# A change to a kernel

A Trainium2 kernel in raw Bass. Each change is traced through the code before it is run; then its result is given, and at the end why.

## The inputs

From the reference program:

~~~python
D_MODEL = 1024
BATCH = 1
SEQ = 512
DEPTH = 1
DEC_BATCH = 1
DEC_SEQ = 2048
PAST_LEN = 128
GRID_W = 64
GLA_HEADS = 4
GLA_DK = 64
GLA_DV = 128
GLA_LOWRANK = 16
GLA_TAU = 16.0
GLA_CHUNK = 64
NA_HEADS = 8
NA_DH = 64
NA_WIN_R = 8
NA_WIN_C = 16
NA_QBLOCK_C = 16
NA_BAND_C = 32
MIX_W = GLA_HEADS * GLA_DV + NA_HEADS * NA_DH
D_FF = 2816
CONV_W = 3
LN_EPS = 1e-5
RMS_EPS = 1e-6
DEEPNORM_ALPHA = (2.0 * DEPTH) ** 0.25
DEEPNORM_BETA = (8.0 * DEPTH) ** -0.25
IN_SIZES = (GLA_HEADS * GLA_DK, GLA_HEADS * GLA_DK, GLA_HEADS * GLA_DV, GLA_HEADS * GLA_DV,
            2 * GLA_LOWRANK, NA_HEADS * NA_DH, NA_HEADS * NA_DH, NA_HEADS * NA_DH)
IN_W = sum(IN_SIZES)
kernel_name = 'hymba_gla_natten_deepnorm_encoder'
_drawn_inputs = setup_inputs
def setup_inputs(seed: int = 0) -> dict:
    key = jax.random.key(seed)
    ks = jax.random.split(key, 24)
    nrm = lambda k, shape, scale: jax.random.normal(k, shape, jnp.float32) * scale
    gain = lambda k, shape: 1.0 + 0.02 * jax.random.normal(k, shape, jnp.float32)
    return {
        'x_prompt': nrm(ks[0], (BATCH, SEQ, D_MODEL), 1.0),
        'x_sample': nrm(ks[1], (DEC_BATCH, DEC_SEQ, D_MODEL), 1.0),
        'ln_in_g': gain(ks[2], (D_MODEL,)),
        'ln_in_b': nrm(ks[3], (D_MODEL,), 0.02),
        'w_in': nrm(ks[4], (DEPTH, D_MODEL, IN_W), D_MODEL ** -0.5),
        'gla_gate_w_fwd': nrm(ks[5], (DEPTH, GLA_LOWRANK, GLA_HEADS * GLA_DK), GLA_LOWRANK ** -0.5),
        'gla_gate_b_fwd': nrm(ks[6], (DEPTH, GLA_HEADS * GLA_DK), 0.1),
        'gla_gate_w_bwd': nrm(ks[7], (DEPTH, GLA_LOWRANK, GLA_HEADS * GLA_DK), GLA_LOWRANK ** -0.5),
        'gla_gate_b_bwd': nrm(ks[8], (DEPTH, GLA_HEADS * GLA_DK), 0.1),
        'gla_norm_g': gain(ks[9], (DEPTH, GLA_DV)),
        'na_rpb': nrm(ks[10], (DEPTH, NA_HEADS, 2 * NA_WIN_R - 1, 2 * NA_WIN_C - 1), 0.1),
        'w_out': nrm(ks[11], (DEPTH, MIX_W, D_MODEL), DEEPNORM_BETA * MIX_W ** -0.5),
        'ln1_g': gain(ks[12], (DEPTH, D_MODEL)),
        'ln1_b': nrm(ks[13], (DEPTH, D_MODEL), 0.02),
        'w_up': nrm(ks[14], (DEPTH, D_MODEL, 2 * D_FF), D_MODEL ** -0.5),
        'conv_w': nrm(ks[15], (DEPTH, CONV_W, 2 * D_FF), CONV_W ** -0.5),
        'conv_b': nrm(ks[16], (DEPTH, 2 * D_FF), 0.02),
        'w_down': nrm(ks[17], (DEPTH, D_FF, D_MODEL), DEEPNORM_BETA * D_FF ** -0.5),
        'ln2_g': gain(ks[18], (DEPTH, D_MODEL)),
        'ln2_b': nrm(ks[19], (DEPTH, D_MODEL), 0.02),
    }
def setup_inputs(seed=0):
    import zlib
    import numpy as np
    out = dict(_drawn_inputs(seed))
    spreads = {}
    factors = {'gla_gate_w_fwd': 3.559,
     'gla_gate_b_fwd': 8.0,
     'gla_gate_w_bwd': 3.74,
     'gla_gate_b_bwd': 8.0,
     'gla_norm_g': 8.0,
     'na_rpb': 8.0,
     'ln1_g': 2.77,
     'conv_b': 6.759,
     'ln2_g': 8.43,
     'ln2_b': 8.253,
     'ln1_b': 6.307}
    for name, (base, spread) in spreads.items():
        noise = np.random.default_rng([zlib.crc32(name.encode()), seed]).standard_normal(out[name].shape)
        drawn = base * np.exp(spread * noise) if base else spread * noise
        out[name] = __import__('jax').numpy.asarray(drawn.astype(out[name].dtype))
    for name, factor in factors.items():
        out[name] = (out[name] * factor).astype(out[name].dtype)
    return out
~~~

## The kernel

This version passes the check below. Parts that the changes do not touch are left out, as marked.

~~~python
from contextlib import ExitStack
import concourse.bass as bass
from concourse import mybir
import numpy as np
ALU = mybir.AluOpType
ACT = mybir.ActivationFunctionType
F32 = mybir.dt.float32
F32R = mybir.dt.float32r
I32 = mybir.dt.int32
AX_X = mybir.AxisListType.X
P = 128
D = 1024
KC = D // P
T_PROMPT, T_SAMPLE = 512, 2048
TOK = T_PROMPT + T_SAMPLE
BLK = 512
NBLK = TOK // BLK
TPB = BLK // P
# ... lines 19 to 24 left out
FC = D_FF // P
LN_EPS, RMS_EPS = 1e-5, 1e-6
ALPHA = 2.0 ** 0.25
# ... lines 28 to 39 left out
def three_pass(pe, out, lhs, rhs, first, last, skip=False):
# ... lines 41 to 45 left out
    def __init__(self, nc, ctx, stage, cleared=False):
        self.nc, self.ctx, self.stage, self.cleared = nc, ctx, stage, cleared
        self.sems = []
    def sb(self, name, shape, dt=F32):
        return self.ctx.enter_context(self.nc.sbuf_tensor(f"{self.stage}_{name}", shape, dt))
    def ps(self, name, shape, dt=F32):
        return self.ctx.enter_context(self.nc.psum_tensor(f"{self.stage}_{name}", shape, dt))
    def sem(self, name):
        if self.cleared:
            return self.nc.alloc_semaphore(name=f"{self.stage}_{name}")
        self.sems.append(self.ctx.enter_context(self.nc.semaphore(f"{self.stage}_{name}")))
        return self.sems[-1]
# ... lines 58 to 74 left out
SEQS = ((0, T_PROMPT // CHUNK), (T_PROMPT // CHUNK, NCHUNK))
CPB = BLK // CHUNK
IN_AT = {0: [45, 53, 61, 69, 77], 1: [49, 57, 65, 73, 81], 2: [109, 113, 117, 121, 125], 3: [129, 133, 137, 141, 145]}
OUT_AT = {0: [96, 99, 102, 105, 108], 1: [112, 116, 120, 124, 128], 2: [144, 148, 152, 155, 158],
          3: [160, 163, 166, 169, 172]}
TAIL = 4
def project_gla(nc, x, ln_g, ln_b, w_pass, w_lr, w_gate, b_gate, norm_g, ident_in, causal_in,
                rpb_pad, xln, xt_s, qk_s, lr_s, kq_s, tok_v, tok_g, tok_nv, rpb_rep, mix_hi, mix_lo):
    ins = sorted(((h, b) for h in range(GLA_H) for b in range(NBLK)), key=lambda hb: IN_AT[hb[0]][hb[1]])
# ... lines 84 to 116 left out
    with nc.cleanup_on_exit(), ExitStack() as ctx:
        st = Store(nc, ctx, "front", cleared=True)
# ... lines 119 to 129 left out
        stats, agg = st.sb("stats", [P, TILES, 2, 6]), st.sb("agg", [P, TILES, 2])
        std, rstd = (st.sb(n, [P, TILES]) for n in ("std", "rstd"))
        eps, rms_eps = st.sb("eps", [P, 1]), st.sb("rms_eps", [P, 1])
# ... lines 133 to 152 left out
        acc = st.ps("acc", [P, UNITS, BLK])
        bank = st.ps("bank", [P, 4, BLK])
        ps_z, ps_k, ps_u = bank[:, 0, :], bank[:, 1, :], bank[:, 2:4, :]
        ps_f, ps_b, ps_o, ps_w = (bank[:, i, :] for i in range(4))
        consts_in, gains_in, consts_set = st.sem("consts_in"), st.sem("gains_in"), st.sem("consts_set")
# ... lines 158 to 402 left out
            def root(T):
                act.wait_ge(measured, 2 * (T + 1))
                act.activation(std[:, T % TILES:T % TILES + 1], agg[:, T % TILES, 1:2], ACT.Sqrt,
                               bias=eps[:, 0:1]).then_inc(rooted, 1)
            def split(m):
                act.wait_ge(w_in[m % RAWS], 16 * (m // RAWS + 1))
                w_place_free(act, m)
                act.activation(w[:, m % WRING, 0, :], raw[:, m % RAWS, :], ACT.Copy).then_inc(w_hi, 1)
# ... lines 411 to 419 left out
            def evict(n, u):
                blk = n // KC
                if u < UNITS - 1:
                    act.wait_ge(acc_done, blk * (UNITS - 1) + u + 1)
                else:
                    act.wait_ge(stepped, n + 1)
                need(act, out_stored[u], 16 * stored_by(blk))
                if blk in VG_BLOCKS:
                    act.activation(out[:, u, VG_W:], acc[:, u, VG_W:], ACT.Silu).then_inc(gated, 1)
                else:
                    act.activation(out[:, u, :], acc[:, u, :], ACT.Copy).then_inc(copied[u], 1)
# ... lines 431 to 533 left out
        def _(dve):
            def measure(T):
                s = T % TILES
                dve.wait_ge(x_in[s], 16 * (T // TILES + 1))
                for half in range(2):
                    ins_ = dve.bn_stats(stats[:, s, half, :], region[:, s, half * BLK:(half + 1) * BLK])
                ins_.then_inc(measured, 1)
                dve.wait_ge(measured, 2 * T + 1)
                dve.bn_aggr(agg[:, s, :], stats[:, s].rearrange("p h s -> p (h s)")).then_inc(measured, 1)
# ... lines 543 to 552 left out
            def split(m):
                dve.wait_ge(w_hi, m + 1)
                dve.tensor_tensor(w[:, m % WRING, 1, :], raw[:, m % RAWS, :], w[:, m % WRING, 0, :].bitcast(F32),
                                  ALU.subtract).then_inc(w_lo, 1)
# ... lines 557 to 564 left out
            def evict(n, u):
                blk = n // KC
                if blk in VG_BLOCKS:
                    dve.wait_ge(gated, VG_BLOCKS.index(blk) * UNITS + u + 1)
                else:
                    dve.wait_ge(acc_done, blk * (UNITS - 1) + u + 1)
                need(dve, out_stored[u], 16 * stored_by(blk))
                width = VG_W if blk in VG_BLOCKS else BLK
                dve.tensor_copy(out[:, u, 0:width], acc[:, u, 0:width]).then_inc(copied[u], 1)
# ... lines 574 to 656 left out
            for n in range(-1, STEPS):
# ... lines 658 to 668 left out
                if p == 0:
                    if n + TURN_AHEAD < PER_PASS:
                        slice_lo(n + TURN_AHEAD)
                    if b + 1 < NBLK and kc < TPB:
                        T = (b + 1) * TPB + kc
# ... lines 674 to 838 left out
ROWS_U = BLK // GRID_W
# ... lines 840 to 842 left out
BIAS_ROWS, BIAS_COLS = 16, 48
# ... lines 844 to 848 left out
TABLE_ROWS = 48
# ... lines 850 to 852 left out
PARTS = ((8, 4, 12, 4), (20, 0, 16, 12), (36, 0, 12, 16), (0, 4, 8, 20))
# ... lines 854 to 857 left out
N_WRING, N_XRING, N_AHEAD, N_S = 12, 8, 6, 4
# ... lines 859 to 870 left out
def natten(nc, xt_s, w_pair, tok_v, rpb_rep, col_mask, row_mask, ident_in, mix_hi, mix_lo):
# ... lines 872 to 878 left out
    with nc.cleanup_on_exit(), ExitStack() as ctx:
        st = Store(nc, ctx, "near", cleared=True)
        ident = st.sb("ident", [P, P])
        cmask, rmask = st.sb("cmask", [P, 3, BAND]), st.sb("rmask", [P, TABLE_ROWS])
        bias = st.sb("bias", [P, 2, BIAS_ROWS, BIAS_COLS])
        table = st.sb("table", [P, 2, 3, TABLE_ROWS, BAND])
# ... lines 885 to 895 left out
        acc = st.ps("acc", [P, 3, BLK])
# ... lines 897 to 899 left out
        consts_in, bias_in = st.sem("consts_in"), st.sem("bias_in")
# ... lines 901 to 1018 left out
            def split(m):
                act.wait_ge(w_in[m % RAWS], 16 * (m // RAWS + 1))
                w_place_free(act, m)
                act.activation(w[:, m % N_WRING, 0, 0:P], raw[:, m % RAWS, 0:P], ACT.Copy, scale=DH ** -0.5)
                act.activation(w[:, m % N_WRING, 0, P:], raw[:, m % RAWS, P:], ACT.Copy).then_inc(w_hi, 1)
            def evict(n):
                B, b = n // KC, where(n)[1]
                act.wait_ge(acc_done, B + 1)
                act.activation(q[:, 0, b, :].rearrange("p (b a c) -> p a b c", b=NQB, c=QB_C),
                               acc[:, (2 * B) % 3, :].rearrange("p (a b c) -> p a b c", b=NQB, c=QB_C), ACT.Copy).then_inc(qk_hi, 1)
                act.wait_ge(stepped, n + 1)
                act.activation(k[:, 0, b * BLK:(b + 1) * BLK], acc[:, (2 * B + 1) % 3, :], ACT.Copy).then_inc(qk_hi, 1)
# ... lines 1031 to 1061 left out
            def split(m):
                dve.wait_ge(w_hi, m + 1)
                hi = w[:, m % N_WRING, 0, :].bitcast(F32)
                dve.scalar_tensor_tensor(w[:, m % N_WRING, 1, 0:P], raw[:, m % RAWS, 0:P], DH ** -0.5, hi[:, 0:P],
                                         ALU.mult, ALU.subtract)
                dve.tensor_tensor(w[:, m % N_WRING, 1, P:], raw[:, m % RAWS, P:], hi[:, P:], ALU.subtract).then_inc(w_lo, 1)
            def evict(n):
                B, b = n // KC, where(n)[1]
                dve.wait_ge(qk_hi, 2 * B + 1)
                order = "p (b a c) -> p a b c"
                dve.tensor_tensor(q[:, 1, b, :].rearrange(order, b=NQB, c=QB_C),
                                  acc[:, (2 * B) % 3, :].rearrange("p (a b c) -> p a b c", b=NQB, c=QB_C),
                                  q[:, 0, b, :].bitcast(F32).rearrange(order, b=NQB, c=QB_C), ALU.subtract).then_inc(qk_lo, 1)
                dve.wait_ge(qk_hi, 2 * B + 2)
                dve.tensor_tensor(k[:, 1, b * BLK:(b + 1) * BLK], acc[:, (2 * B + 1) % 3, :],
                                  k[:, 0, b * BLK:(b + 1) * BLK].bitcast(F32), ALU.subtract).then_inc(qk_lo, 1)
# ... lines 1078 to 1125 left out
        def _(pe):
# ... lines 1127 to 1155 left out
            def turn(j):
                groups = UNITS_NA[jobs[j][1]][1]
                if j == 0:
                    pe.wait_ge(consts_in, 48)
                for side in range(2):
                    pe.wait_ge(p_done, 2 * j + side + 1)
                    need(pe, pt_dve if side else pt_act, j)
                    for g in range(groups):
                        mm = pe.transpose(ps_t[:, side, g * P:(g + 1) * P], s[:, j % N_S, side, g * P:(g + 1) * P], ident[:])
                    mm.then_inc(t_done, 1)
            def weigh_values(j):
# ... lines 1167 to 1177 left out
                for g in range(groups):
                    for side in range(2):
                        mm = pe.matmul(ps_o[half_of(side), cb * P:(cb + 1) * P], v[:, first + g, cb, half_of(side)],
# ... lines 1181 to 1191 left out
HALF = D // 2
EDGE = 2
NBANK = 4
NW = 4
NRAW = 2
NGK = KC
GK_AHEAD = 6
UNITS_UP = 2 * FC
# ... lines 1200 to 1205 stand in the diff
    for b in range(NBLK):
        table += [(UP, b, u) for u in range(UNITS_UP)]
        if b + 1 < NBLK:
            table += [(MIX, b + 1, j) for j in range(SLOTS_MIX)]
        table += [(DOWN, b, j) for j in range(SLOTS_DOWN)]
    return table
def trunk(nc, xln, mix_hi, mix_lo, w_out, w_up, w_down, wo_s, wu_s, wd_s, conv, ln1_g, ln1_b, ln2_g, ln2_b, ident_in,
          x1, y_all):
    table = slot_table()
    place = {key: n for n, key in enumerate(table)}
    fresh = [b == 0 for _, b, _ in table]
# ... lines 1217 to 1227 left out
    with ExitStack() as ctx:
        st = Store(nc, ctx, "trunk")
# ... lines 1230 to 1237 left out
        gain1, shift1 = st.sb("gain1", [P, D]), st.sb("shift1", [P, D])
        gain2, shift2 = st.sb("gain2", [P, D]), st.sb("shift2", [P, D])
        cw = st.sb("cw", [P, FC, 2, 4])
        ident = st.sb("ident", [P, P])
        carry = st.sb("carry", [P, FC, 2, EDGE])
        stats, agg = st.sb("stats", [P, TPB, 2, 6]), st.sb("agg", [P, TPB, 2])
        std, rstd, eps = st.sb("std", [P, TPB]), st.sb("rstd", [P, TPB]), st.sb("eps", [P, 1])
        offset = st.sb("offset", [P, TPB])
        stats_last, agg_last = st.sb("stats_last", [1, 2, 6]), st.sb("agg_last", [1, 2])
        std_last, rstd_last, offset_last = (st.sb(f"{n}_last", [1, 1]) for n in ("std", "rstd", "offset"))
        last_t = st.sb("last_t", [P, 2, 2, FC])
        last_g = st.sb("last_g", [P, FC])
        ones = st.sb("ones", [P, 1])
        acc = raw[:].rearrange("p a (b n) -> p a b n", b=2)
        y_last = g[0:1, 0:2, :].rearrange("p a n -> p (a n)")
        ps_h = st.ps("ps_h", [P, NBANK, BLK])
        ps_f = st.ps("ps_f", [P, TPB, HALF])
        consts_in, consts_set = st.sem("consts_in"), st.sem("consts_set")
        raw_in = [st.sem(f"raw_in_{i}") for i in range(NRAW)]
        w_in = [st.sem(f"w_in_{i}") for i in range(NW)]
        w_stored = [st.sem(f"w_stored_{i}") for i in range(NW)]
        m_in = [st.sem(f"m_in_{kc}") for kc in range(KC)]
        w_used = st.sem("w_used")
        split_hi, split_lo = st.sem("split_hi"), st.sem("split_lo")
        h_out = st.sem("h_out")
        edge_set, edge_saved, conv_step = st.sem("edge_set"), st.sem("edge_saved"), st.sem("conv_step")
        silu_done, g_done = st.sem("silu_done"), st.sem("g_done")
        gk_hi, gk_lo, gk_used = st.sem("gk_hi"), st.sem("gk_lo"), st.sem("gk_used")
        f_done, added = st.sem("f_done"), st.sem("added")
# ... lines 1267 to 1273 stand in the diff
        last_step, last_silu, acc_step = st.sem("last_step"), st.sem("last_silu"), st.sem("acc_step")
# ... lines 1275 to 1281 stand in the diff
        def evicted(b, stage):
# ... lines 1283 to 1290 stand in the diff
            at = T_PROMPT - 1 + (b - 1) * BLK + t * P
            skip = int(b == 1 and t == 0)
            return slice(at + skip, at + P), skip
        def tok(b, t):
            return slice(b * BLK + t * P, b * BLK + (t + 1) * P)
        def ring_free(eng, n):
            if n >= NW:
# ... lines 1298 to 1303 stand in the diff
            if b == LAST and stage == DOWN and j >= NW:
                eng.wait_ge(acc_step, 4 * (j - NW + 1))
            if b == 1:
                first = place[stage, 0, j]
                eng.wait_ge(w_stored[first % NW], 16 * (store_no[first] + 1))
            src = (wo_s, wu_s, wd_s)[stage][j]
            eng.dma_start(w[:, n % NW].bitcast(F32), src).then_inc(w_in[n % NW], 16)
# ... lines 1311 to 1330 left out
        def _(sp):
# ... lines 1332 to 1344 left out
            for n, (stage, b, j) in enumerate(table):
                if fresh[n]:
# ... lines 1347 to 1349 left out
                    src = (w_out, w_up, w_down)[stage][j]
                    sp.dma_start(raw[:, fi % NRAW], src).then_inc(raw_in[fi % NRAW], 16)
# ... lines 1352 to 1355 left out
                    if n == 5:
                        sp.dma_start(gain1[:], ln1_g.partition_broadcast(P)).then_inc(consts_in, 16)
# ... lines 1358 to 1365 stand in the diff
                    if n % 2 == 0:
                        load_split(sp, n)
                if stage == UP and b < LAST and 10 <= j < 10 + KC:
                    load_m(b + 1, j - 10)
        @block.gpsimd
        def _(pool):
            def load_rows(b, stage, t):
# ... lines 1373 to 1379 left out
                else:
                    rows, skip = out_rows(b, t)
# ... lines 1382 to 1391 left out
            def store_x1(b, t):
                pool.wait_ge(ln1_step, (b * TPB + t + 1) * 3)
                pool.dma_start(x1[tok(b, t), :], y[:, t, :]).then_inc(x1_stored[t], 16)
            def finish(b, t):
                k = b * TPB + t
                pool.wait_ge(centred, k + 1)
                pool.tensor_tensor(y[:, t, :], y[:, t, :], gain2[:], ALU.mult).then_inc(gained, 1)
                pool.wait_ge(gained, 2 * k + 1)
                pool.tensor_tensor(y[:, t, :], y[:, t, :], shift2[:], ALU.add).then_inc(gained, 1)
# ... lines 1401 to 1411 stand in the diff
                        finish(b - 1, t)
                if b < LAST:
                    for t in range(TPB):
                        load_rows(b + 1, MIX, t)
                    for t in range(TPB):
                        store_x1(b + 1, t)
                for t in range(TPB):
# ... lines 1419 to 1431 stand in the diff
        @block.scalar
        def _(act):
            def split(n):
                fi = fresh_no[n]
                act.wait_ge(raw_in[fi % NRAW], 16 * (fi // NRAW + 1))
# ... lines 1437 to 1444 stand in the diff
            def turn_out(b, t):
# ... lines 1446 to 1452 stand in the diff
                i, at = c % 2, 1 if b == 0 else EDGE
                act.wait_ge(w_used, place[UP, b, u] + 1)
                need(act, g_done, b * FC + c - 1)
# ... lines 1456 to 1459 left out
                act.activation(tt[:, i, s, :], ps_h[:, u % NBANK, :], ACT.Identity, bias=tap[:, 3:4],
                               scale=tap[:, at:at + 1]).then_inc(h_out, 1)
# ... lines 1462 to 1464 left out
            def split_g(b, r):
                k = r % FC
                act.wait_ge(g_done, b * FC + k + 1)
                gk_free(act, b, r)
                act.activation(m[:, 0, r % NGK, :], g[:, k, :], ACT.Copy).then_inc(gk_hi, 1)
            act.wait_ge(consts_set, 5)
            split(0)
            split(1)
            for n, (stage, b, j) in enumerate(table):
                ahead(n)
                load = n + NW - 1
                if load < len(table) and load % 2 and not fresh[load]:
# ... lines 1477 to 1486 stand in the diff
                of, steps = gk_steps(stage, b, j)
                for r in steps:
                    split_g(of, r)
                if stage == DOWN:
                    if j == 0:
                        if b < LAST:
                            root(b + 1, MIX)
                        else:
                            act.wait_ge(last_step, 4)
# ... lines 1496 to 1511 stand in the diff
                fi = fresh_no[n]
                dve.wait_ge(split_hi, fi + 1)
# ... lines 1514 to 1537 stand in the diff
                    ins = measure(b, stage, 1, t)
                ins.then_inc(stats_done, 1)
                dve.wait_ge(stats_done, k + 1)
                for t in range(TPB):
                    ins = dve.bn_aggr(agg[:, t, :], stats[:, t].rearrange("p h s -> p (h s)"))
                ins.then_inc(var_done, 1)
# ... lines 1544 to 1547 left out
            def inverse(b, stage):
                k = norms(b, stage)
                dve.wait_ge(std_done, k + 1)
                dve.reciprocal(rstd[:], std[:]).then_inc(rstd_done, 1)
            def centre(b, stage, t, sem):
                dve.wait_ge(rstd_done, norms(b, stage) + 1)
                dve.tensor_scalar(y[:, t, :], y[:, t, :], agg[:, t, 0:1], rstd[:, t:t + 1],
                                  ALU.subtract, ALU.mult).then_inc(sem, 1)
# ... lines 1556 to 1563 stand in the diff
                dve.tensor_tensor(y[:, t, :], y[:, t, :], shift1[:], ALU.add).then_inc(ln1_step, 1)
            def turn_out(b, t):
                for half in range(2):
# ... lines 1567 to 1573 stand in the diff
                if b:
                    e = ((b - 1) * FC + c) * 2 + s
                    need(dve, edge_saved, e + 1 - 2 * FC if b > 1 else 0)
                    need(dve, conv_step, (b * UNITS_UP + 2 * c + s - 4) * 2 + 2)
                    dve.tensor_copy(hb[:, c % 2, s, 0:EDGE], carry[:, c, s, :]).then_inc(edge_set, 1)
            def product(b, c):
                i = c % 2
                dve.wait_ge(silu_done, b * FC + c + 1)
# ... lines 1582 to 1627 left out
            def last_rows(j):
                n = place[DOWN, LAST, j]
                half, pair = divmod(j, SLOTS_DOWN // 2)
                dve.wait_ge(w_in[n % NW], 16 * load_no[n])
                for i in range(2):
                    for hl in range(2):
# ... lines 1634 to 1636 left out
                        dve.scalar_tensor_tensor(a, w[:, n % NW, hl, i * HALF:(i + 1) * HALF].bitcast(F32),
                                                 last_g[:, 2 * pair + i:2 * pair + i + 1], a,
                                                 ALU.mult, ALU.add).then_inc(acc_step, 1)
            dve.memset(eps[:], LN_EPS).then_inc(consts_set, 1)
            dve.memset(ones[:], 1.0).then_inc(consts_set, 1)
            dve.memset(carry[:], 0.0).then_inc(consts_set, 1)
            dve.memset(hb[:, :, :, 0:1], 0.0).then_inc(consts_set, 1)
            dve.memset(hb[:, :, :, BLK + 1:BLK + 2], 0.0).then_inc(consts_set, 1)
            dve.wait_ge(consts_set, 5)
            split(0)
            split(1)
            for n, (stage, b, j) in enumerate(table):
                ahead(n)
# ... lines 1650 to 1659 stand in the diff
                        statistics(b - 1, DOWN)
                    if b and 4 <= j < 4 + TPB:
                        if j == 4:
                            inverse(b - 1, DOWN)
                        centre(b - 1, DOWN, j - 4, centred)
                    up(b, j)
                    if j == UNITS_UP - 1:
                        product(b, FC - 1)
# ... lines 1668 to 1681 stand in the diff
                    if b < LAST:
                        if j == 0:
                            inverse(b + 1, MIX)
# ... lines 1685 to 1690 left out
                            last_product()
                        last_rows(j)
                    if j == SLOTS_DOWN // 2 - 1:
# ... lines 1694 to 1731 stand in the diff
                if fresh[n]:
                    pe.wait_ge(split_lo, fresh_no[n] + 1)
# ... lines 1734 to 1748 stand in the diff
                if u == 0:
                    pe.wait_ge(xt_lo, (b + 1) * TPB * 2)
                if u >= NBANK:
                    pe.wait_ge(h_out, b * UNITS_UP + u - NBANK + 1)
                for kc in range(KC):
                    cols = slice(kc * P, (kc + 1) * P)
                    mm = three_pass(pe, ps_h[:, u % NBANK, :], (w[:, n % NW, 0, cols], w[:, n % NW, 1, cols]),
# ... lines 1756 to 1759 left out
            def add_to(n, t, i, lhs, first, last, ps=ps_f):
                cols, out = slice(t * P, (t + 1) * P), slice(i * HALF, (i + 1) * HALF)
                return three_pass(pe, ps[:, t, :], (lhs[0][:, cols], lhs[1][:, cols]),
                                  (w[:, n % NW, 0, out], w[:, n % NW, 1, out]), first, last)
            def mix(n, b, j):
                half, pair = divmod(j, SLOTS_MIX // 2)
# ... lines 1766 to 1769 left out
                for t, i in ([(t, i) for t in range(TPB) for i in range(2)] if closing else
# ... lines 1771 to 1774 left out
                    mm = add_to(n, t, i, (m[:, 0, k], m[:, 1, k]), k == 0, k == KC - 1, ps_h if half and b == 0 else ps_f)
# ... lines 1776 to 1778 left out
            def down(n, b, j):
                half, pair = divmod(j, SLOTS_DOWN // 2)
                closing = pair == SLOTS_DOWN // 2 - 1
                for t, i in ([(t, i) for t in range(TPB) for i in range(2)] if closing else
# ... lines 1783 to 1785 left out
                    if t == 0:
                        pe.wait_ge(gk_lo, b * 2 * FC + r + 1)
                    if k == 0:
                        bank_free(b, DOWN, half, t)
                    mm = add_to(n, t, i, (m[:, 0, r % NGK], m[:, 1, r % NGK]), k == 0, k == FC - 1)
                    if i == 0 and t == TPB - 1:
                        mm.then_inc(gk_used, 1)
# ... lines 1793 to 1818 stand in the diff
    xln, x1 = scratch("xln", TOK, D), scratch("x1", TOK, D)
    xt_s, qk_s = scratch("xt_s", NBLK, KC, P, 2, BLK), scratch("qk_s", GLA_H, P, TOK)
    lr_s, kq_s = scratch("lr_s", 4 * LOWRANK, TOK), scratch("kq_s", GLA_H, NBLK, P, 2, BLK)
# ... lines 1822 to 1839 left out
    half = GLA_H * DV // 2
# ... lines 1841 to 1877 left out
    y_all = nc.dram_tensor("y_all", (TOK, D), F32, kind="ExternalOutput").ap()
# ... lines 1879 to 1882 left out
~~~

## The check

Each version is built for the chip and then run in the instruction-level simulator with its race detector on. The run must end, and the outputs must be finite and agree with the reference within bounds. A version can fail by a data race, a semaphore race, a deadlock, NaN or inf, wrong values, a read of memory that it has not written, or a refusal by the build. The simulator fills memory that was never written with NaN and refuses most reads of bytes that still belong to an earlier tile. The race detector takes semaphore waits and drains, with what follows from them, as order. Queue order serves between TensorE's matmuls and transposes, except in the row-tile case below; on another engine it does not order a compute instruction's write after an earlier compute instruction's read, whatever the distance. It also counts as data races, when nothing orders them, two engines on one PSUM bank and 32-partition quadrant, reads included; two matmuls from different row tiles of one tiling mode into one bank and quadrant; and two Pool instructions in which different Q7 cores both read or both write the same 16 partitions, the cores being counted from each operand's start partition. A wait on an engine's compute instruction covers its earlier compute instructions. Most reads of SBUF or PSUM bytes last written under another tensor's name are refused, padding included.

## Change 1, to the kernel above

~~~diff
--- before.py
+++ after.py
@@ -1200,6 +1200,7 @@
 SLOTS_MIX = 2 * KC // 2
 SLOTS_DOWN = FC
 MIX, UP, DOWN = range(3)
+MIX_GROUP, DOWN_GROUP = NW, 3
 S0_TOK = T_PROMPT
 def slot_table():
     table = [(MIX, 0, half * (SLOTS_MIX // 2) + pair) for pair in range(SLOTS_MIX // 2) for half in range(2)]
@@ -1267,7 +1268,9 @@
         y_in = [st.sem(f"y_in_{t}") for t in range(TPB)]
         stats_done, var_done, std_done, rstd_done = (st.sem(n) for n in ("stats_done", "var_done", "std_done", "rstd_done"))
         ln1_step, centred, gained = st.sem("ln1_step"), st.sem("centred"), st.sem("gained")
-        centre_set, end_gained = st.sem("centre_set"), st.sem("end_gained")
+        tile_done, tile_stats, tile_var = st.sem("tile_done"), st.sem("tile_stats"), st.sem("tile_var")
+        tile_std, tile_rstd, end_gained = st.sem("tile_std"), st.sem("tile_rstd"), st.sem("end_gained")
+        late_in = st.sem("late_in")
         x1_stored = [st.sem(f"x1_stored_{t}") for t in range(TPB)]
         y_stored = [st.sem(f"y_stored_{t}") for t in range(TPB)]
         tr_done, xt_hi, xt_lo = st.sem("tr_done"), st.sem("xt_hi"), st.sem("xt_lo")
@@ -1275,7 +1278,10 @@
         last_sum, last_in, last_out = st.sem("last_sum"), st.sem("last_in"), st.sem("last_out")
         block = ctx.enter_context(nc.Block())
         LAST = NBLK - 1
+        MIX_CLOSES, DOWN_CLOSES = SLOTS_MIX - MIX_GROUP, SLOTS_DOWN - DOWN_GROUP
         EVICTS = 2 * TPB
+        END_ORDER = (0, 1, TPB, 2, 3)
+        MIX_LAST = SLOTS_MIX - 1
         def need(eng, sem, value):
             if value > 0:
                 eng.wait_ge(sem, value)
@@ -1283,8 +1289,10 @@
             if stage == MIX:
                 return EVICTS * (2 * b - 1 if b else 0)
             return EVICTS * (2 * b + (2 if b < LAST else 1))
+        def rows_in(b, stage):
+            return evicted(b, stage) // EVICTS
         def norms(b, stage):
-            return evicted(b, stage) // EVICTS
+            return rows_in(b, stage) - 1
         def out_rows(b, t):
             if b == 0:
                 return slice(t * P, (t + 1) * P), 0
@@ -1298,6 +1306,10 @@
                 eng.wait_ge(w_used, n - NW + 1)
                 if fresh[n - NW]:
                     eng.wait_ge(w_stored[n % NW], 16 * (store_no[n - NW] + 1))
+        def turn_bank(b, t, half):
+            if b == 0:
+                return (ps_f, ps_h)[half][:, t, :]
+            return ps_h[:, 2 * (t % 2) + half, :]
         def load_split(eng, n):
             stage, b, j = table[n]
             ring_free(eng, n)
@@ -1358,8 +1370,9 @@
                         sp.dma_start(shift1[:], ln1_b.partition_broadcast(P)).then_inc(consts_in, 16)
                         sp.dma_start(ident[:], ident_in).then_inc(consts_in, 16)
                         sp.dma_start(cw[:], conv).then_inc(consts_in, 16)
-                        sp.dma_start(gain2[:], ln2_g.partition_broadcast(P)).then_inc(consts_in, 16)
-                        sp.dma_start(shift2[:], ln2_b.partition_broadcast(P)).then_inc(consts_in, 16)
+                    if n == SLOTS_MIX + 4:
+                        sp.dma_start(gain2[:], ln2_g.partition_broadcast(P)).then_inc(late_in, 16)
+                        sp.dma_start(shift2[:], ln2_b.partition_broadcast(P)).then_inc(late_in, 16)
                 else:
                     while unstored:
                         store_fresh(unstored.pop(0))
@@ -1401,11 +1414,12 @@
                 pool.wait_ge(gained, 2 * k + 2)
                 rows, skip = out_rows(b, t)
                 pool.dma_start(y_all[rows, :], y[skip:P, t, :]).then_inc(y_stored[t], 16)
+            pool.wait_ge(w_used, 1)
             for t in range(TPB):
                 load_rows(0, MIX, t)
-            pool.wait_ge(consts_in, 96)
             for t in range(TPB):
                 store_x1(0, t)
+            pool.wait_ge(late_in, 32)
             for b in range(NBLK):
                 if b:
                     for t in range(TPB):
@@ -1419,13 +1433,12 @@
                     load_rows(b, DOWN, t)
             pool.wait_ge(gk_lo, LAST * 2 * FC + FC + 2)
             pool.dma_start(y_last, x1[TOK - 1:TOK, :]).then_inc(last_in, 16)
-            finish(LAST, 0)
-            for i, t in enumerate(range(1, TPB)):
-                rows, skip = out_rows(LAST, t)
-                pool.wait_ge(end_gained, 2 * (i + 1))
-                pool.dma_start(y_all[rows, :], y[:, t, :]).then_inc(y_stored[t], 16)
-            pool.wait_ge(end_gained, 2 * TPB)
-            pool.dma_start(y_all[TOK - 1:TOK, :], y_last).then_inc(last_out, 16)
+            for i in END_ORDER:
+                pool.wait_ge(end_gained, 2 * (END_ORDER.index(i) + 1))
+                if i < TPB:
+                    pool.dma_start(y_all[out_rows(LAST, i)[0], :], y[:, i, :]).then_inc(y_stored[i], 16)
+                else:
+                    pool.dma_start(y_all[TOK - 1:TOK, :], y_last).then_inc(last_out, 16)
             for t in range(TPB):
                 pool.wait_ge(y_stored[t], 16 * NBLK)
             pool.wait_ge(last_out, 16)
@@ -1437,8 +1450,11 @@
                 ring_free(act, n)
                 act.activation(w[:, n % NW, 0], raw[:, fi % NRAW], ACT.Copy).then_inc(split_hi, 1)
             def ahead(n):
-                if n + 2 < len(table) and fresh[n + 2]:
+                if n + 2 < len(table) and fresh[n + 2] and n not in (MIX_LAST - 1, MIX_LAST):
                     split(n + 2)
+            def tile_root(i, std_of, agg_of, eps_of):
+                act.wait_ge(tile_var, i + 1)
+                act.activation(std_of, agg_of[:, 1:2], ACT.Sqrt, bias=eps_of).then_inc(tile_std, 1)
             def root(b, stage):
                 act.wait_ge(var_done, norms(b, stage) + 1)
                 act.activation(std[:], agg[:, :, 1], ACT.Sqrt, bias=eps[:, 0:1]).then_inc(std_done, 1)
@@ -1446,7 +1462,7 @@
                 for half in range(2):
                     act.wait_ge(tr_done, (b * TPB + t) * 2 + half + 1)
                     act.activation(xt[:, 0, half * 4:half * 4 + 4, t * P:(t + 1) * P],
-                                   ps_h[:, 2 * (t % 2) + half, :].rearrange("p (c n) -> p c n", n=P),
+                                   turn_bank(b, t, half).rearrange("p (c n) -> p c n", n=P),
                                    ACT.Copy).then_inc(xt_hi, 1)
             def up(b, u):
                 c, s = divmod(u, 2)
@@ -1477,10 +1493,16 @@
                     load_split(act, load)
                 if stage == UP:
                     if b == 0 and j == 0:
-                        root(0, MIX)
                         for t in range(TPB):
-                            turn_out(0, t)
-                        act.wait_ge(consts_in, 96)
+                            tile_root(t, std[:, t:t + 1], agg[:, t, :], eps[:, 0:1])
+                            if t == 2:
+                                turn_out(0, 0)
+                        turn_out(0, 1)
+                        split(MIX_LAST + 1)
+                        turn_out(0, 2)
+                        turn_out(0, 3)
+                        split(MIX_LAST + 2)
+                        act.wait_ge(consts_in, 64)
                     if b and j == 3:
                         root(b - 1, DOWN)
                     up(b, j)
@@ -1496,16 +1518,11 @@
                             act.activation(last_t[:, 1, 0, :], last_t[:, 0, 0, :], ACT.Silu).then_inc(last_silu, 1)
                     if b < LAST and 2 <= j < 2 + TPB:
                         turn_out(b + 1, j - 2)
-            for t in range(TPB):
-                act.wait_ge(var_done, 2 * NBLK - 1 + t + 1)
-                act.activation(std[:, t:t + 1], agg[:, t, 1:2], ACT.Sqrt, bias=eps[:, 0:1]).then_inc(std_done, 1)
-                act.wait_ge(centre_set, t + 1)
-                act.activation(y[:, t, :], y[:, t, :], ACT.Identity, bias=offset[:, t:t + 1],
-                               scale=rstd[:, t:t + 1]).then_inc(centred, 1)
-            act.wait_ge(var_done, 2 * NBLK - 1 + TPB + 1)
-            act.activation(std_last[:], agg_last[:, 1:2], ACT.Sqrt, bias=eps[0:1, 0:1]).then_inc(std_done, 1)
-            act.wait_ge(centre_set, TPB + 1)
-            act.activation(y_last, y_last, ACT.Identity, bias=offset_last[:], scale=rstd_last[:]).then_inc(centred, 1)
+            for i in END_ORDER:
+                if i < TPB:
+                    tile_root(TPB + END_ORDER.index(i), std[:, i:i + 1], agg[:, i, :], eps[:, 0:1])
+                else:
+                    tile_root(TPB + END_ORDER.index(i), std_last[:], agg_last[:], eps[0:1, 0:1])
         @block.vector
         def _(dve):
             def split(n):
@@ -1514,24 +1531,51 @@
                 dve.tensor_tensor(w[:, n % NW, 1], raw[:, fi % NRAW], w[:, n % NW, 0].bitcast(F32),
                                   ALU.subtract).then_inc(split_lo, 1)
             def ahead(n):
-                if n + 2 < len(table) and fresh[n + 2]:
+                if n + 2 < len(table) and fresh[n + 2] and n not in (MIX_LAST - 1, MIX_LAST):
                     split(n + 2)
             def evict(b, stage, half, tiles=range(TPB)):
                 e = evicted(b, stage) + half * TPB
                 for t in tiles:
                     if half == 0:
-                        dve.wait_ge(y_in[t], 16 * (norms(b, stage) + 1))
+                        dve.wait_ge(y_in[t], 16 * (rows_in(b, stage) + 1))
                     if t < TPB - 1:
-                        dve.wait_ge(f_done, e // TPB * (TPB - 1) + t + 1)
+                        dve.wait_ge(f_done, (e // TPB - 2) * (TPB - 1) + t + 1)
                     else:
                         last = SLOTS_MIX if stage == MIX else SLOTS_DOWN
                         dve.wait_ge(w_used, place[stage, b, (half + 1) * last // 2 - 1] + 1)
-                    part = y[:, t, half * HALF:(half + 1) * HALF]
-                    src = ps_h if (b, stage, half) == (0, MIX, 1) else ps_f
-                    dve.scalar_tensor_tensor(part, part, ALPHA, src[:, t, :], ALU.mult, ALU.add).then_inc(added, 1)
+                    add_rows(t, half, ps_f)
+            def add_rows(t, half, src):
+                part = y[:, t, half * HALF:(half + 1) * HALF]
+                dve.scalar_tensor_tensor(part, part, ALPHA, src[:, t, :], ALU.mult, ALU.add).then_inc(added, 1)
             def measure(b, stage, half, t):
                 dve.wait_ge(added, evicted(b, stage) + half * TPB + t + 1)
                 return dve.bn_stats(stats[:, t, half, :], y[:, t, half * HALF:(half + 1) * HALF])
+            def tile_norm(i, rows, stats_of, agg_of, std_of, rstd_of, gain_of, shift_of, done, base):
+                dve.wait_ge(tile_stats, i + 1)
+                dve.bn_aggr(agg_of, stats_of).then_inc(tile_var, 1)
+                dve.wait_ge(tile_var, i + 1)
+                dve.scalar_tensor_tensor(rows, rows, agg_of[:, 0:1], gain_of, ALU.subtract, ALU.mult).then_inc(done, 1)
+                dve.wait_ge(tile_std, i + 1)
+                dve.reciprocal(rstd_of, std_of).then_inc(tile_rstd, 1)
+                dve.wait_ge(tile_rstd, i + 1)
+                dve.wait_ge(done, base + 1)
+                return dve.scalar_tensor_tensor(rows, rows, rstd_of, shift_of, ALU.mult, ALU.add)
+            def first_norm(t):
+                dve.wait_ge(y_in[t], 16)
+                if t < TPB - 1:
+                    dve.wait_ge(tile_done, t + 1)
+                else:
+                    dve.wait_ge(w_used, SLOTS_MIX)
+                for half, src in enumerate((ps_f, ps_h)):
+                    add_rows(t, half, src)
+                for half in range(2):
+                    dve.wait_ge(added, 2 * t + half + 1)
+                    ins = dve.bn_stats(stats[:, t, half, :], y[:, t, half * HALF:(half + 1) * HALF])
+                ins.then_inc(tile_stats, 1)
+                if t == 0:
+                    dve.wait_ge(consts_in, 64)
+                tile_norm(t, y[:, t, :], stats[:, t].rearrange("p h s -> p (h s)"), agg[:, t, :], std[:, t:t + 1],
+                          rstd[:, t:t + 1], gain1[:], shift1[:], ln1_step, 3 * t).then_inc(ln1_step, 2)
             def statistics(b, stage):
                 k = norms(b, stage)
                 for t in range(TPB):
@@ -1556,8 +1600,6 @@
             def norm1(b, t):
                 centre(b, MIX, t, ln1_step)
                 k = (b * TPB + t) * 3
-                if b == 0 and t == 0:
-                    dve.wait_ge(consts_in, 96)
                 dve.wait_ge(ln1_step, k + 1)
                 dve.tensor_tensor(y[:, t, :], y[:, t, :], gain1[:], ALU.mult).then_inc(ln1_step, 1)
                 dve.wait_ge(ln1_step, k + 2)
@@ -1567,7 +1609,7 @@
                     dve.wait_ge(xt_hi, (b * TPB + t) * 2 + half + 1)
                     at = (slice(None), slice(half * 4, half * 4 + 4), slice(t * P, (t + 1) * P))
                     dve.tensor_tensor(xt[:, 1, half * 4:half * 4 + 4, t * P:(t + 1) * P],
-                                      ps_h[:, 2 * (t % 2) + half, :].rearrange("p (c n) -> p c n", n=P),
+                                      turn_bank(b, t, half).rearrange("p (c n) -> p c n", n=P),
                                       xt[:, 0, half * 4:half * 4 + 4, t * P:(t + 1) * P].bitcast(F32),
                                       ALU.subtract).then_inc(xt_lo, 1)
             def edge_in(b, c, s):
@@ -1650,10 +1692,14 @@
                 if stage == UP:
                     if b == 0 and j == 0:
                         for t in range(TPB):
-                            norm1(0, t)
-                            if t:
-                                turn_out(0, t - 1)
-                        turn_out(0, TPB - 1)
+                            first_norm(t)
+                            if t == 2:
+                                turn_out(0, 0)
+                        turn_out(0, 1)
+                        split(MIX_LAST + 1)
+                        turn_out(0, 2)
+                        turn_out(0, 3)
+                        split(MIX_LAST + 2)
                     if j == 0:
                         edge_in(b, 0, 0)
                     if b and j == 1:
@@ -1668,14 +1714,12 @@
                 of, steps = gk_steps(stage, b, j)
                 for r in steps:
                     split_g(of, r)
-                if stage == MIX:
+                if stage == MIX and b:
                     if j == SLOTS_MIX // 2 - 1:
                         first_half(b, MIX)
                     if j == SLOTS_MIX - 1:
                         evict(b, MIX, 1)
                         statistics(b, MIX)
-                        if b == 0:
-                            inverse(0, MIX)
                 if stage == DOWN:
                     if j == 0 and b == LAST:
                         last_token()
@@ -1694,38 +1738,31 @@
                         first_half(b, DOWN)
                     if j == SLOTS_DOWN - 1 and b < LAST:
                         evict(b, DOWN, 1)
-            end = 2 * NBLK - 1
-            def end_norm(i, agg_of, std_of, rstd_of, offset_of, stats_of):
-                dve.wait_ge(stats_done, end + i + 1)
-                dve.bn_aggr(agg_of, stats_of).then_inc(var_done, 1)
-                dve.wait_ge(std_done, end + i + 1)
-                dve.reciprocal(rstd_of, std_of).then_inc(rstd_done, 1)
-                dve.wait_ge(rstd_done, end + i + 1)
-                dve.tensor_scalar(offset_of, agg_of[:, 0:1], rstd_of, -1.0, ALU.mult, ALU.mult).then_inc(centre_set, 1)
-            for t in range(TPB):
-                evict(LAST, DOWN, 1, [t])
-                measure(LAST, DOWN, 1, t).then_inc(stats_done, 1)
-                end_norm(t, agg[:, t, :], std[:, t:t + 1], rstd[:, t:t + 1], offset[:, t:t + 1],
-                         stats[:, t].rearrange("p h s -> p (h s)"))
-            dve.wait_ge(last_in, 16)
-            dve.wait_ge(last_sum, 1)
-            for half in range(2):
-                part = y_last[:, half * HALF:(half + 1) * HALF]
-                dve.scalar_tensor_tensor(part, part, ALPHA, ps_h[0:1, half, :], ALU.mult, ALU.add).then_inc(added, 1)
-            dve.wait_ge(added, 2 * NBLK * EVICTS + 2)
-            for half in range(2):
-                ins = dve.bn_stats(stats_last[:, half, :], y_last[:, half * HALF:(half + 1) * HALF])
-            ins.then_inc(stats_done, 1)
-            end_norm(TPB, agg_last[:], std_last[:], rstd_last[:], offset_last[:],
-                     stats_last[:].rearrange("p h s -> p (h s)"))
-            def end_gain(i, rows, gain_of, shift_of, order):
-                dve.wait_ge(centred, order)
-                dve.tensor_tensor(rows, rows, gain_of, ALU.mult).then_inc(end_gained, 1)
-                dve.wait_ge(end_gained, 2 * i + 1)
-                dve.tensor_tensor(rows, rows, shift_of, ALU.add).then_inc(end_gained, 1)
-            for i, t in enumerate(range(1, TPB)):
-                end_gain(i, y[:, t, :], gain2[:], shift2[:], LAST * TPB + t + 1)
-            end_gain(TPB - 1, y_last, gain2[0:1, :], shift2[0:1, :], NBLK * TPB + 1)
+            base = evicted(LAST, DOWN) + TPB
+            dve.wait_ge(late_in, 32)
+            for k, i in enumerate(END_ORDER):
+                if i < TPB:
+                    if i < TPB - 1:
+                        dve.wait_ge(tile_done, TPB - 1 + i + 1)
+                    else:
+                        dve.wait_ge(w_used, len(table))
+                    add_rows(i, 1, ps_f)
+                    dve.wait_ge(added, base + sum(2 if o == TPB else 1 for o in END_ORDER[:k]) + 1)
+                    dve.bn_stats(stats[:, i, 1, :], y[:, i, HALF:]).then_inc(tile_stats, 1)
+                    tile_norm(TPB + k, y[:, i, :], stats[:, i].rearrange("p h s -> p (h s)"), agg[:, i, :], std[:, i:i + 1],
+                              rstd[:, i:i + 1], gain2[:], shift2[:], end_gained, 2 * k).then_inc(end_gained, 1)
+                    continue
+                dve.wait_ge(last_in, 16)
+                dve.wait_ge(last_sum, 1)
+                for half in range(2):
+                    part = y_last[:, half * HALF:(half + 1) * HALF]
+                    dve.scalar_tensor_tensor(part, part, ALPHA, ps_h[0:1, half, :], ALU.mult, ALU.add).then_inc(added, 1)
+                dve.wait_ge(added, base + k + 2)
+                for half in range(2):
+                    ins = dve.bn_stats(stats_last[:, half, :], y_last[:, half * HALF:(half + 1) * HALF])
+                ins.then_inc(tile_stats, 1)
+                tile_norm(TPB + k, y_last, stats_last[:].rearrange("p h s -> p (h s)"), agg_last[:], std_last[:], rstd_last[:],
+                          gain2[0:1, :], shift2[0:1, :], end_gained, 2 * k).then_inc(end_gained, 1)
         @block.tensor
         def _(pe):
             def ready(n):
@@ -1734,15 +1771,19 @@
                 else:
                     pe.wait_ge(w_in[n % NW], 16 * load_no[n])
             def turn(b, t):
+                if (b, t) == (0, 0):
+                    pe.wait_ge(consts_in, 64)
                 pe.wait_ge(ln1_step, (b * TPB + t + 1) * 3)
                 for half in range(2):
-                    if t >= 2:
+                    if b == 0:
+                        pe.wait_ge(added, 2 * (t + 1))
+                    elif t >= 2:
                         pe.wait_ge(xt_lo, (b * TPB + t - 2) * 2 + half + 1)
                     else:
                         need(pe, h_out, b * UNITS_UP)
                     for q in range(4):
                         kc = half * 4 + q
-                        mm = pe.transpose(ps_h[:, 2 * (t % 2) + half, q * P:(q + 1) * P],
+                        mm = pe.transpose(turn_bank(b, t, half)[:, q * P:(q + 1) * P],
                                           y[:, t, kc * P:(kc + 1) * P], ident[:])
                     mm.then_inc(tr_done, 1)
             def up(n, b, u):
@@ -1793,26 +1834,69 @@
                     if closing and i == 1 and t < TPB - 1:
                         mm.then_inc(f_done, 1)
                 mm.then_inc(w_used, 1)
+            def mix_group():
+                for t in range(TPB):
+                    if t == TPB - 1:
+                        turn(0, 0)
+                    for n in range(MIX_CLOSES, SLOTS_MIX):
+                        half, pair = divmod(table[n][2], SLOTS_MIX // 2)
+                        if t == 0:
+                            ready(n)
+                        for i in range(2):
+                            k = 2 * pair + i
+                            if t == 0 and half == 0:
+                                pe.wait_ge(m_in[k], 32)
+                            mm = add_to(n, t, i, (m[:, 0, k], m[:, 1, k]), False, k == KC - 1, ps_h if half else ps_f)
+                        if t == TPB - 1:
+                            mm.then_inc(w_used, 1)
+                    if t < TPB - 1:
+                        mm.then_inc(tile_done, 1)
+            def down_group(n0):
+                for t in range(TPB):
+                    for n in range(n0, len(table)):
+                        pair = table[n][2] - SLOTS_DOWN // 2
+                        if t == 0:
+                            ready(n)
+                        for i in range(2):
+                            k = 2 * pair + i
+                            r = FC + k
+                            if t == 0:
+                                pe.wait_ge(gk_lo, LAST * 2 * FC + r + 1)
+                            mm = add_to(n, t, i, (m[:, 0, r % NGK], m[:, 1, r % NGK]), False, k == FC - 1)
+                        if t == TPB - 1:
+                            mm.then_inc(w_used, 1)
+                    if t < TPB - 1:
+                        mm.then_inc(tile_done, 1)
+                    if t == 1:
+                        last_sums()
+            def last_sums():
+                pe.wait_ge(acc_step, 4 * FC)
+                pe.wait_ge(h_out, NBLK * UNITS_UP)
+                for half in range(2):
+                    pe.matmul(ps_h[0:1, half, :], ones[:], acc[:, 0, half, :], start=True, stop=False)
+                    mm = pe.matmul(ps_h[0:1, half, :], ones[:], acc[:, 1, half, :], start=False, stop=True)
+                mm.then_inc(last_sum, 1)
             for n, (stage, b, j) in enumerate(table):
+                if stage == MIX and b == 0 and n >= MIX_CLOSES:
+                    if n == MIX_CLOSES:
+                        mix_group()
+                    continue
+                if stage == DOWN and b == LAST and j >= DOWN_CLOSES:
+                    if j == DOWN_CLOSES:
+                        down_group(n)
+                    continue
                 ready(n)
                 if stage == MIX:
                     mix(n, b, j)
                 elif stage == UP:
                     if b == 0 and j == 0:
-                        pe.wait_ge(consts_in, 96)
-                        for t in range(TPB):
+                        for t in range(1, TPB):
                             turn(0, t)
                     up(n, b, j)
                 else:
                     down(n, b, j)
                     if b < LAST and 2 <= j < 2 + TPB:
                         turn(b + 1, j - 2)
-            pe.wait_ge(acc_step, 4 * FC)
-            pe.wait_ge(h_out, NBLK * UNITS_UP)
-            for half in range(2):
-                pe.matmul(ps_h[0:1, half, :], ones[:], acc[:, 0, half, :], start=True, stop=False)
-                mm = pe.matmul(ps_h[0:1, half, :], ones[:], acc[:, 1, half, :], start=False, stop=True)
-            mm.then_inc(last_sum, 1)
 def encoder(nc, a, y_all):
     def scratch(name, *shape):
         return nc.dram_tensor(name, shape, F32).ap()
~~~

### Trace

1. The hunks in diff order.
 - Constants: `MIX_GROUP, DOWN_GROUP = NW, 3`.
 - Semaphores: `centre_set` goes; `tile_done`, `tile_stats`, `tile_var`, `tile_std`, `tile_rstd` and `late_in` arrive.
 - Helpers: `MIX_CLOSES`, `DOWN_CLOSES`, `END_ORDER`, `MIX_LAST`, `rows_in`; `norms` shifts down by one.
 - `turn_bank` picks `ps_f`/`ps_h` banks for block 0.
 - SP: `gain2`/`shift2` loads move to slot 12 and count on `late_in`.
 - Pool: waits on `w_used` and `late_in`; the end stores follow `END_ORDER`.
 - ScalarE: `ahead` skips two slots; `tile_root` is new; the UP-0 prologue and the tail are reordered.
 - VectorE: the same `ahead` guard; `add_rows`, `tile_norm`, `first_norm`; new prologue and tail.
 - TensorE: `turn` waits, `mix_group`, `down_group`, `last_sums`; the slot loop skips grouped slots.

2. The constants in numbers: KC = 8, SLOTS_MIX = 8, NW = 4, TPB = 4, NBLK = 5, FC = 22. So MIX_CLOSES = 4, MIX_LAST = 7, DOWN_CLOSES = 19. Block 0's MIX slots are n = 0..7 with j = 0, 4, 1, 5, 2, 6, 3, 7. UP of block 0 begins at n = 8, and `fresh` is true for every slot of block 0, so n = 8, 9, 10 are all fresh.

3. `mix_group` on TensorE. It starts at n = 4 and goes through slots 4..7 for t = 0, 1, 2, 3. At t = 0, `ready(n)` needs `split_lo` of 5..8. ScalarE and VectorE reach those through `ahead(2)`..`ahead(5)`, whose `ring_free` needs `w_used` of 1..4, given by the ungrouped slots 0..3. The accumulation flag `first` is False here, and is right, because pair 0 (n = 0 for half 0, n = 1 for half 1) opened the groups at k == 0. Tiles 0..2 can therefore run, and each ends with `mm.then_inc(tile_done, 1)`.

4. `w_used` in the group. The increment is under `if t == TPB - 1: mm.then_inc(w_used, 1)`, so slots 4..7 give 5, 6, 7, 8 only during t = 3. Before t = 3 comes `if t == TPB - 1: turn(0, 0)`. So `w_used` stays at 4 until `turn(0, 0)` passes.

5. What `turn(0, 0)` needs first: `consts_in` of 64 and `pe.wait_ge(ln1_step, (b * TPB + t + 1) * 3)`, that is, 3. `consts_in` has four block-0 loads at n = 5 (gain1, shift1, ident, cw), so 64 is the right total. `ln1_step` reaches 3 from `first_norm(0)`: 1 from the centring step in `tile_norm`, 2 from the final one. That function waits for `dve.wait_ge(tile_std, i + 1)` with i = 0, and the increment is ScalarE's `tile_root(0, ...)`.

6. Where ScalarE issues `tile_root(0, ...)`. It stands in the loop under `if stage == UP:` / `if b == 0 and j == 0:`, hence at n = 8. The loop's head is `ahead(n)`, then the optional `load_split`, then that branch. Question: what does `ahead(8)` do first? The guard is `n + 2 < len(table) and fresh[n + 2] and n not in (MIX_LAST - 1, MIX_LAST)`. With n = 8 the excluded pair is (6, 7), so the guard is true and `split(10)` is issued.
 The excluded slots 6 and 7 held back `split(8)` and `split(9)`, which now stand inside the UP branch as `split(MIX_LAST + 1)` and `split(MIX_LAST + 2)`. So slot 10 is split ahead of 8 and 9, and ahead of every `tile_root`.

7. Can `split(10)` on ScalarE finish? It waits first for `raw_in[fi % NRAW]`: with fi = 10 (each of the first eleven slots is fresh), `raw_in[0]` at 96, the sixth load into `raw[0]`. The lines that free a raw slot for SP are left out, so that wait alone is not judged. The next is printed: `ring_free(act, 10)` gives `eng.wait_ge(w_used, n - NW + 1)` = 7.
 By step 4, 7 is given by slot 6 at t = 3, after `turn(0, 0)`. By step 5, `turn(0, 0)` needs `ln1_step` 3, which needs `tile_std` 1, which ScalarE issues after `split(10)`. The Trainium skill says ScalarE's queue is strict FIFO, and the semaphore wait in the stream stands before the roots. The chain closes on itself: ScalarE waits for TensorE, TensorE for VectorE, VectorE for ScalarE.

8. Could another increment lift `w_used` to 7? Its sources are the one per slot at the end of the TensorE slot functions and of the groups. After n = 3 the loop enters `mix_group` and does not get to any later slot until that returns. No other engine's printed code increments it.

9. VectorE independently: at n = 8 its loop also calls `ahead(8)` first. That is `split(10)`, with `dve.wait_ge(split_hi, fi + 1)` = 11. `split_hi` has 8 at this point (slots 0..7) and ScalarE is stuck before the ninth. VectorE therefore never gets to `first_norm(0)`, so the same slot blocks `ln1_step` a second time. Even without ScalarE's block, 11 would need slots 8, 9 and 10 all split, while `split(8)` on both engines comes after.

10. Other changed places, briefly. `norms` is one less because block 0's MIX norm left the shared semaphores: `rows_in(1, MIX) = 1`, so `norms(1, MIX) = 0`, consistent with `stats_done` starting afresh there. `evict` uses `e // TPB - 2` groups, as the two MIX-0 halves no longer count on `f_done`; the first caller has e = 8 and index 0.
 `first_norm` increments `added` in tile order, two per tile, and `turn` for block 0 waits for `2 * (t + 1)` before overwriting `ps_f`/`ps_h`; this orders the write after both reads. The end's `base` is `evicted(4, DOWN) + 4` = 76, and the sums over `END_ORDER` add 1, 1, 2, 1, 1. None of these is reached in the run.

11. Before the hang, is an earlier failure met? TensorE's tiles 0..2 write `ps_f` and `ps_h` while VectorE and ScalarE sit in semaphore waits, so no reader meets those banks. Pool's `load_rows` comes after `w_used` 1 and then waits for `ln1_step`. The cycle of steps 6 to 9 has no dependence on timing; it is met in every schedule. The forecast is that the run stalls with ScalarE and VectorE held in `split(10)` and TensorE held in `turn(0, 0)`.

Verdict before the run: it deadlocks (chance of passing: 3 in 100).

### Result

The version deadlocked.

~~~text
DeadlockException: Deadlock detected!
simulate(): machine quiescent with 6 timeline(s) still parked — deadlock:
  Core 0: DVE waits for ACT, ACT waits for SP, SP waits for DVE.
  Core 0: DVE is stuck at I-19246 (TensorTensor, kernel.py:1531): trunk_split_hi (Sem121) is 8 and must be >= 11. ACT I-16581 (Activation, kernel.py:1451) would add 1, but comes 1 instruction after I-16580, where ACT is stuck; 65 more instructions would add to it.
  Core 0: ACT is stuck at I-16580 (EventSemaphore, just before kernel.py:1451): trunk_raw_in_0 (Sem102) is 80 and must be >= 96. SP I-15664 (DMACopy, kernel.py:1363) would add 16, but comes 1 instruction after I-15663, where SP is stuck; 31 more instructions would add to it.
  Core 0: SP is stuck at I-15663 (DMACopy, kernel.py:1349): trunk_split_lo (Sem122) is 8 and must be >= 9. DVE I-19246 (TensorTensor, kernel.py:1531) would add 1, but DVE is stuck at it; 65 more instructions would add to it.
  Core 0: PE is stuck at I-23235 (EventSemaphore, just before kernel.py:1786): trunk_ln1_step (Sem142) is 0 and must be >= 3. DVE I-19259 (TensorScalarPtr, kernel.py:1557) would add 1, but comes 8 instructions after I-19246, where DVE is stuck; 55 more instructions would add to it.
  Core 0: PL is stuck at I-16282 (DMACopy, kernel.py:1407): trunk_ln1_step (Sem142) is 0 and must be >= 3. DVE I-19259 (TensorScalarPtr, kernel.py:1557) would add 1, but comes 8 instructions after I-19246, where DVE is stuck; 55 more instructions would add to it.
~~~

## Trying a fix

Steps 6 and 9 found it: `ahead(8)` issues `split(10)` before `split(8)`. ACT's `trunk_raw_in_0` 80 of 96, SP's `trunk_split_lo` 8 of 9 and DVE's `trunk_split_hi` 8 of 11 close the cycle. Slot 10 must follow slot 9; PE's `ready(8)` must follow the turns.

~~~diff
--- before.py
+++ after.py
@@ -1451,5 +1451,5 @@
                 act.activation(w[:, n % NW, 0], raw[:, fi % NRAW], ACT.Copy).then_inc(split_hi, 1)
             def ahead(n):
-                if n + 2 < len(table) and fresh[n + 2] and n not in (MIX_LAST - 1, MIX_LAST):
+                if n + 2 < len(table) and fresh[n + 2] and n not in range(MIX_LAST - 1, MIX_LAST + 2):
                     split(n + 2)
             def tile_root(i, std_of, agg_of, eps_of):
@@ -1503,4 +1503,5 @@
                         turn_out(0, 3)
                         split(MIX_LAST + 2)
+                        split(MIX_LAST + 3)
                         act.wait_ge(consts_in, 64)
                     if b and j == 3:
@@ -1532,5 +1533,5 @@
                                   ALU.subtract).then_inc(split_lo, 1)
             def ahead(n):
-                if n + 2 < len(table) and fresh[n + 2] and n not in (MIX_LAST - 1, MIX_LAST):
+                if n + 2 < len(table) and fresh[n + 2] and n not in range(MIX_LAST - 1, MIX_LAST + 2):
                     split(n + 2)
             def evict(b, stage, half, tiles=range(TPB)):
@@ -1701,4 +1702,5 @@
                         turn_out(0, 3)
                         split(MIX_LAST + 2)
+                        split(MIX_LAST + 3)
                     if j == 0:
                         edge_in(b, 0, 0)
@@ -1886,11 +1888,11 @@
                         down_group(n)
                     continue
+                if stage == UP and b == 0 and j == 0:
+                    for t in range(1, TPB):
+                        turn(0, t)
                 ready(n)
                 if stage == MIX:
                     mix(n, b, j)
                 elif stage == UP:
-                    if b == 0 and j == 0:
-                        for t in range(1, TPB):
-                            turn(0, t)
                     up(n, b, j)
                 else:
~~~

Slots 8, 9 and 10 are now split in order after `first_norm(3)`, when `w_used` is 8. The second edit group matters too: `ready(8)` needs `split(8)`, which follows `turn_out(0, 1)`, which needs `turn(0, 1)`; the turns now come first. The printed counts of the prologue and tail agree. Left-out bank waits and store timing remain the risk, so a hidden race is possible but less likely than a pass. Chance of passing: 77 in 100.

The patched version passed the check.

The run confirms that slots 8, 9 and 10, split in order, let the program end with outputs in bounds; the patched version was not run on a chip. The patch cures the fault and keeps the change's grouped tiles. It gives up issuing `split(10)` ahead of the prologue. No run tested the move of `ready(n)` behind `turn(0, 1..3)` alone, so its need rests on the printed lines, and holds while `split(8)` stands behind `turn_out(0, 1)`.

## Why change 1 failed

The rule comes from the code: a queued split may not precede the splits whose counts it waits for. Before the change, `ahead(6)`, `ahead(7)` and `ahead(8)` issued slots 8, 9 and 10 in order, ahead of the prologue, and so gave `ready(8)` its count before any turn was due.

A chip would hang too: the Trainium skill's PSUM page calls the ScalarE and VectorE queues strict FIFO.

The trace in hindsight. The forecast was right. Step 6 decided it, and step 9 gave the exact VectorE wait. Step 7 is false in its link: "ScalarE waits for TensorE, TensorE for VectorE, VectorE for ScalarE". ScalarE stood one wait earlier, on `raw_in`, so the cycle ran ScalarE, SP, VectorE; `ring_free(act, 10)` was not reached. Step 11 carries the same wrong link where it says of the cycle of steps 6 to 9 that "it is met in every schedule". Step 7 had set the `raw_in` wait aside because SP's freeing lines were left out; the result settles it. The `w_used` chain would have blocked next (7 needed, 4 given), which was not run. The patched version lacks it, since the roots come before `split(10)`. Step 11's resting places for ScalarE, VectorE and TensorE match the message. The trace missed the second deadlock, at `ready(8)`, which the first one hid and no run showed.

To carry over. When split or prefetch calls are held back for certain slots and reissued inside a later slot's branch, list each engine's calls in queue order, the loop-head call included, and check that no call waits for a count that a later call on that queue must supply, directly or through the waits of other engines.
